# A change to a kernel

A Trainium2 kernel in raw Bass. Each change is traced through the code before it is run; then its result is given, and at the end why.

## The inputs

From the reference program:

~~~python
D_MODEL = 1024
BATCH = 1
SEQ = 1024
DEPTH = 1
N_META = 16
D_MIX = D_MODEL
LRU_WIDTH = D_MIX // 2
LRU_HEADS = 8
LRU_HEAD_DIM = LRU_WIDTH // LRU_HEADS
LRU_CONV = 4
LRU_C = 8.0
MLA_HEADS = 8
QK_NOPE = 64
QK_ROPE = 32
QK_DIM = QK_NOPE + QK_ROPE
V_DIM = (D_MIX - LRU_WIDTH) // MLA_HEADS
Q_LORA = 256
KV_LORA = 128
ROPE_THETA = 10000.0
Q_BLOCK = 128
D_FF = 2816
FFN_CONV = 3
EPS = 1e-6
NEG_INF = -1e30
IN_COLS = 2 * LRU_WIDTH + Q_LORA + KV_LORA + QK_ROPE
kernel_name = "hymba_rglru_mla_convglu_encoder"
_drawn_inputs = setup_inputs
def setup_inputs(seed: int = 0) -> dict:
    key = jax.random.key(seed)
    ks = jax.random.split(key, 32)
    f32 = jnp.float32
    def nrm(k, shape, fan_in):
        return jax.random.normal(k, shape, f32) * (fan_in ** -0.5)
    def gain(k, shape):
        return 1.0 + 0.02 * jax.random.normal(k, shape, f32)
    L = DEPTH
    a0 = jax.random.uniform(ks[10], (L, 2, LRU_WIDTH), f32, 0.9, 0.999)
    return {
        "x": jax.random.normal(ks[0], (BATCH, SEQ, D_MODEL), f32),
        "meta_tokens": jax.random.normal(ks[1], (N_META, D_MODEL), f32),
        "norm_mix_g": gain(ks[2], (L, D_MODEL)),
        "w_in": nrm(ks[3], (L, D_MODEL, IN_COLS), D_MODEL),
        "conv_lru_w": nrm(ks[4], (L, LRU_CONV, LRU_WIDTH), LRU_CONV),
        "conv_lru_b": 0.01 * jax.random.normal(ks[5], (L, LRU_WIDTH), f32),
        "lru_w_a": nrm(ks[6], (L, 2, LRU_HEADS, LRU_HEAD_DIM, LRU_HEAD_DIM), LRU_HEAD_DIM),
        "lru_b_a": 0.1 * jax.random.normal(ks[7], (L, 2, LRU_WIDTH), f32),
        "lru_w_x": nrm(ks[8], (L, 2, LRU_HEADS, LRU_HEAD_DIM, LRU_HEAD_DIM), LRU_HEAD_DIM),
        "lru_b_x": 0.1 * jax.random.normal(ks[9], (L, 2, LRU_WIDTH), f32),
        "lru_lambda": jnp.log(a0) - jnp.log1p(-a0),
        "lru_gate_g": gain(ks[11], (L, LRU_WIDTH)),
        "q_latent_g": gain(ks[12], (L, Q_LORA)),
        "w_uq": nrm(ks[13], (L, Q_LORA, MLA_HEADS * QK_DIM), Q_LORA),
        "kv_latent_g": gain(ks[14], (L, KV_LORA)),
        "w_ukv": nrm(ks[15], (L, KV_LORA, MLA_HEADS * (QK_NOPE + V_DIM)), KV_LORA),
        "q_norm_g": gain(ks[16], (L, QK_DIM)),
        "k_norm_g": gain(ks[17], (L, QK_DIM)),
        "mla_out_g": gain(ks[18], (L, MLA_HEADS * V_DIM)),
        "w_out": nrm(ks[19], (L, D_MIX, D_MODEL), D_MIX),
        "norm_ffn_g": gain(ks[20], (L, D_MODEL)),
        "w_ffn_up": nrm(ks[21], (L, D_MODEL, 2 * D_FF), D_MODEL),
        "conv_ffn_w": nrm(ks[22], (L, FFN_CONV, D_FF), FFN_CONV),
        "conv_ffn_b": 0.01 * jax.random.normal(ks[23], (L, D_FF), f32),
        "w_ffn_down": nrm(ks[24], (L, D_FF, D_MODEL), D_FF),
    }
def setup_inputs(seed=0):
    import zlib
    import numpy as np
    out = dict(_drawn_inputs(seed))
    spreads = {}
    factors = {'lru_b_a': 4.846,
     'lru_b_x': 3.138,
     'lru_gate_g': 5.191,
     'q_latent_g': 5.53,
     'kv_latent_g': 3.043,
     'q_norm_g': 5.045,
     'k_norm_g': 5.48,
     'mla_out_g': 5.512,
     'norm_ffn_g': 5.176,
     'conv_ffn_b': 8.0}
    for name, (base, spread) in spreads.items():
        noise = np.random.default_rng([zlib.crc32(name.encode()), seed]).standard_normal(out[name].shape)
        drawn = base * np.exp(spread * noise) if base else spread * noise
        out[name] = __import__('jax').numpy.asarray(drawn.astype(out[name].dtype))
    for name, factor in factors.items():
        out[name] = (out[name] * factor).astype(out[name].dtype)
    return out
~~~

## The kernel

This version passes the check below. Parts that the changes do not touch are left out, as marked.

~~~python
from contextlib import ExitStack
import numpy as np
import concourse.bass as bass
from concourse import mybir
F32 = mybir.dt.float32
F32R = mybir.dt.float32r
ACT = mybir.ActivationFunctionType
ALU = mybir.AluOpType
AX = mybir.AxisListType
P = 128
D = 1024
KD = D // P
META = 16
SEQ = 1024
T = META + SEQ
XT = SEQ // P
NT = XT + 1
# ... lines 18 to 21 left out
HEADS = 8
NOPE, ROPE = 64, 32
QK = NOPE + ROPE
VD = 64
QL, KVL = 256, 128
FF = 2816
NFF = FF // P
EPS = 1e-6
CH = [(0, 348), (348, 346), (694, 346)]
WORD = 4
def token_rows(i):
    return (P, META + P * i) if i < XT else (META, 0)
# ... lines 34 to 40 stand in the diff
class Place:
    BASE = 16512
    def __init__(self, nc):
        self.nc = nc
    def __call__(self, name, at, shape, dtype=F32, parts=P):
        words = int(np.prod(shape))
# ... lines 47 to 53 left out
def f32(ap):
    return ap.bitcast(F32)
def chain(eng, sem):
    n = [0]
    def link(ins):
        n[0] += 1
        ins.then_inc(sem, 1)
        eng.wait_ge(sem, n[0])
    return link
def split_products(nc, out, w_h, w_l, x_h, x_l, first, last):
    nc.tensor.matmul(out, w_h, x_h, start=first, stop=False)
    nc.tensor.matmul(out, w_h, x_l, start=False, stop=False)
    return nc.tensor.matmul(out, w_l, x_h, start=False, stop=last)
# ... lines 67 to 71 left out
    at = M_SMALL
# ... lines 73 to 81 left out
def mix_phase(nc, place, con, yl, cq, kpe_fm, psum, dram, sem):
    at = M_A
# ... lines 84 to 98 left out
    X = [place(f"lru_x{d}", at + T * (4 + d), (T,)) for d in range(2)]
    S = [place(f"lru_s{d}", at + T * (6 + d), (T,)) for d in range(2)]
# ... lines 101 to 105 left out
    par = con["par"]
# ... lines 107 to 114 left out
    for kind, f in order:
# ... lines 116 to 123 left out
    def bank(u):
        return psum[at_unit[u] % 8]
# ... lines 126 to 136 left out
        kind, f = tiles[n]
        eng.wait_ge(sem["unit_done"], at_unit[(kind, f, 2)] + 1)
    with nc.Block() as block:
        @block.sync
        def _(sp):
            sp.dma_start(par, dram["par"]).then_inc(sem["par_in"], 16)
# ... lines 143 to 162 left out
            for n, name in enumerate(["ident", "gqk", "rope_c", "rope_s"]):
                sp.dma_start(con[name], dram[name]).then_inc(sem["con_in"], 16)
# ... lines 165 to 167 left out
        def _(pool):
            link = chain(pool, sem["pool_link"])
            nc.gpsimd.memset(con["ones"], 1.0).then_inc(sem["ones"], 1)
            nc.gpsimd.memset(xpad[:, 0:2], 0.0).then_inc(sem["pads"], 1)
            nc.gpsimd.memset(xpad[:, T + 2:T + 3], 0.0).then_inc(sem["pads"], 1)
            def split_w(n):
# ... lines 174 to 179 left out
                nc.gpsimd.tensor_tensor(w_l[n % 2][:, :, 0:cols], raw, f32(w_h[n % 2][:, :, 0:cols]),
                                        ALU.subtract).then_inc(sem["w_split"], 1)
# ... lines 182 to 219 left out
        def _(act):
# ... lines 221 to 230 left out
            nc.scalar.activation(con["lam_t"][:, 1, :], con["lam_t"][:, 0, :], ACT.Exp, scale=-1.0).then_inc(sem["lam_e"], 1)
# ... lines 232 to 261 left out
        def _(dve):
            link = chain(dve, sem["dve_link"])
            dve.wait_ge(sem["par_in"], 16)
            for k in range(KD):
# ... lines 266 to 272 left out
                else:
                    dve.wait_ge(sem["x_acc"], k)
                    nc.vector.tensor_tensor(acc, acc, sq[k % 2], ALU.add).then_inc(sem["x_acc"], 1)
            link(nc.vector.tensor_scalar(con["hb"], par[:, COLS["gate_b"]:COLS["gate_b"] + 4 * LF], 0.5, None, ALU.mult))
            lt = con["lam_t"]
# ... lines 278 to 293 left out
            nc.vector.tensor_scalar(con["sp4n"], s, -LRU_C / 2, None, ALU.mult).then_inc(sem["lam_done"], 1)
            def variance(c):
                c0, cn = CH[c]
                wait_unit(dve, ("s", 0, c))
                nc.vector.tensor_scalar(rb[:, c0:c0 + cn], bank(("s", 0, c))[:, 0:cn], 1.0 / D, EPS,
                                        ALU.mult, ALU.add).then_inc(sem["unit_read_dve"], 1)
# ... lines 300 to 328 left out
            def recurrence(f):
# ... lines 330 to 335 left out
                for d in range(2):
# ... lines 337 to 339 left out
                    if d == 0:
                        nc.vector.tensor_tensor_scan(S[0], A[0], X[0], 0.0, ALU.mult, ALU.add).then_inc(sem["scanned"], 1)
                    else:
                        nc.vector.tensor_tensor_scan(S[1][:, ::-1], A[1][:, ::-1], X[1][:, ::-1], 0.0,
                                                     ALU.mult, ALU.add).then_inc(sem["scanned"], 1)
# ... lines 345 to 374 left out
        def _(pe):
# ... lines 376 to 392 left out
            for kind, f in order:
# ... lines 394 to 404 left out
                elif kind == "G":
                    pe.wait_ge(sem["gw_split"], 1)
                    pe.wait_ge(sem["xc_lo"], f + 1)
                    for u in units:
                        if u[:2] != ("G", f):
                            continue
                        _, _, d, w, c = u
                        c0, cn = CH[c]
                        m = 4 * f + 2 * d + w
                        wait_bank(pe, u)
                        split_products(nc, bank(u)[:, 0:cn], gw_h[:, m, :], gw_l[:, m, :], xc_h[:, c0:c0 + cn],
                                       xc_l[:, c0:c0 + cn], True, True).then_inc(sem["unit_done"], 1)
                else:
# ... lines 418 to 423 stand in the diff
def qkv_phase(nc, place, con, cq, kpe_fm, qk, v, bank, dram, sem):
    at = M_2
    c_h = place("c_h", at, (3, T), F32R); at += 3 * T
    c_l = place("c_l", at, (3, T), F32R); at += 3 * T
    NQ, NKV = HEADS * QK, HEADS * (NOPE + VD)
    uq_h = place("uq_h", at, (2, NQ), F32R); at += 2 * NQ
# ... lines 430 to 457 stand in the diff
            sp.dma_start(uq_raw, dram["w_uq"].rearrange("(k p) n -> p k n", p=P)).then_inc(sem["uq_in"], 16)
# ... lines 459 to 611 stand in the diff
                    cols = slice(b * NKV // 2, (b + 1) * NKV // 2)
                    ins = split_products(nc, kv_ps(i)[0:n, cols], c_h[:, 2, tok(i)], c_l[:, 2, tok(i)],
                                         ukv_h[:, cols], ukv_l[:, cols], True, True)
                ins.then_inc(sem["kv_mm"], 1)
M_YM = 53208 - (KD // 2) * (SEQ + 2) - 8
M_YM -= M_YM % 8
SLOTS = NT
def attention_phase(nc, place, con, qk, v, ym, bank, dram, sem):
    at = M_2
    q_h = [place(f"q_h{b}", at + T * b, (T,), F32R, QK + 1) for b in range(2)]; at += 2 * T
    q_l = [place(f"q_l{b}", at + T * b, (T,), F32R, QK) for b in range(2)]; at += 2 * T
    k_h = [place(f"k_h{b}", at + T * b, (T,), F32R, QK + 1) for b in range(2)]; at += 2 * T
    k_l = [place(f"k_l{b}", at + T * b, (T,), F32R, QK) for b in range(2)]; at += 2 * T
# ... lines 625 to 643 left out
    ident, ones = con["ident"], con["ones"]
# ... lines 645 to 669 left out
    def side_of(j):
        n = number[j]
        return bank([6, 7, 0, 1, 2, 3][n % 6] if n < first else 6 + (n - first) % 2, 1)
    def before(j):
        n = number[j]
        if n < first:
            return jobs[n - 6:n - 5] if n >= 6 else []
        return jobs[n - 2:n - 1] if n > first else jobs[n - 2:n]
    def hi_upto(j):
        return sum(HIGH.get(i[0], 0) for i in jobs[:number[j]])
# ... lines 680 to 685 stand in the diff
        return ym[half_of(h), h // 2, 0:SEQ]
    def rows(g):
        return P if g % SLOTS < XT else META
    G = HEADS * SLOTS
    def summed(g):
        return XT * (g // SLOTS) + max(g % SLOTS, 1)
    with nc.Block() as block:
        @block.sync
        def _(sp):
            sp.dma_start(sel, dram["sel"]).then_inc(sem["sel_in"], 16)
            for h in range(HEADS):
# ... lines 697 to 701 left out
            sp.wait_ge(sem["x_in"], 16 * HEADS)
# ... lines 703 to 705 left out
        def _(pool):
# ... lines 707 to 716 left out
            for h in range(HEADS + 1):
                for s in range(SLOTS):
                    g = SLOTS * h + s
                    n = rows(g)
                    if g < G:
                        pool.wait_ge(sem["e_full"], g + 1)
                        e = e_f[g % 3]
                        if s == 1:
                            if h >= 2:
                                pool.wait_ge(sem["side_done"], number[("l", h - 2)] + 1)
                            if h >= 1:
                                pool.wait_ge(sem["e_summed"], summed(g - 2))
                            nc.gpsimd.tensor_tensor(es[h % 2], e_f[(g - 1) % 3], e, ALU.add).then_inc(sem["e_summed"], 1)
                        elif s > 1:
                            if h >= 1 and s == 3:
                                pool.wait_ge(sem["o_sum"], h)
                            pool.wait_ge(sem["e_summed"], summed(g - 1))
                            nc.gpsimd.tensor_tensor(es[h % 2][0:n], es[h % 2][0:n], e[0:n], ALU.add)\
                              .then_inc(sem["e_summed"], 1)
                    if h >= 1 and s == 2:
                        pool.wait_ge(sem["o_hi"], h)
                        pool.wait_ge(sem["o_low"], h)
                        pool.wait_ge(sem["e_summed"], summed(min(g, G - 1)))
                        y = y_of(h - 1)
                        nc.gpsimd.tensor_tensor(y, y, o_lo[half_of(h - 1)], ALU.add).then_inc(sem["o_sum"], 1)
        @block.scalar
        def _(act):
            def job(j):
                kind, h = j
                b = h % 2
                side = side_of(j)
                if kind in HIGH or kind in BY_ACT:
                    act.wait_ge(sem["side_done"], number[j] + 1)
# ... lines 750 to 759 stand in the diff
                    ins = nc.scalar.activation(x_e.rearrange("p t h c -> p (t h) c")[:, :, 0:2],
                                               side[:, 0:NT * NX].rearrange("p (n c) -> p n c", c=2), ACT.Copy)
                elif kind == "xo":
                    ins = nc.scalar.activation(x_v[0:VD, 0, :], side[VD:P, 0:2 * NX], ACT.Copy)
                elif kind == "r":
                    if h:
                        act.wait_ge(sem["row_in"], 16 * h)
                    nc.scalar.activation(r_row, side[0:XT, 0:P], ACT.Copy, scale=-1.0).then_inc(sem["side_read_act"], 1)
# ... lines 768 to 778 left out
                ins.then_inc(sem["side_hi"], 1)
            act.wait_ge(sem["b_set"], 4)
            for h, s in steps:
                g = SLOTS * h + s
                if h >= 1 and s == 2:
# ... lines 784 to 786 left out
                    nc.scalar.activation(o_lo[half_of(h - 1)], o_ps[VD:P], ACT.Copy).then_inc(sem["o_low"], 1)
# ... lines 788 to 791 left out
                if 0 <= g < G:
                    n = rows(g)
                    act.wait_ge(sem["s_done"], g + 1)
                    if g >= 3:
                        act.wait_ge(sem["e_summed"], summed(g - 3))
                        act.wait_ge(sem["e_lo"], 2 * (g - 2))
                        act.wait_ge(sem["pv_done"], g - 2)
                    nc.scalar.activation(e_f[g % 3][0:n], s_ps(g)[0:n], ACT.Exp, scale=SCALE).then_inc(sem["e_full"], 1)
                    nc.scalar.activation(e_h[g % 3][0:n], s_ps(g)[0:n], ACT.Exp, scale=SCALE).then_inc(sem["e_hi"], 1)
# ... lines 801 to 808 left out
        def _(dve):
            link = chain(dve, sem["dve_link3"])
            n_hi = [0]
            def job(j):
# ... lines 813 to 815 left out
                if kind in HIGH:
                    n_hi[0] += HIGH[kind]
                    dve.wait_ge(sem["side_hi"], n_hi[0])
                elif kind not in BY_ACT:
                    dve.wait_ge(sem["side_done"], number[j] + 1)
# ... lines 821 to 832 stand in the diff
                elif kind == "am":
                    s3 = side[:, 0:XT * META].rearrange("p (i n) -> p i n", n=META)
                    link(nc.vector.tensor_reduce(mx3[:, 2 * XT:3 * XT], s3, AX.X, ALU.max))
                    wait_read(dve, ("a15", h))
                    ins = nc.vector.tensor_reduce(mx_all, mx3.rearrange("p (c t) -> p t c", c=3), AX.X, ALU.max)
                elif kind == "l":
                    ins = nc.vector.reciprocal(rl, side[:, 0:2 * XT].rearrange("p (i t) -> p i t", t=2)[:, :, 0])
                elif kind == "rt":
                    ins = nc.vector.tensor_tensor(rl_r[32:32 + XT], side[0:XT, 0:P], f32(rl_r[0:XT]), ALU.subtract)
# ... lines 842 to 850 left out
                elif kind == "xo":
                    link(nc.vector.tensor_tensor(x_v[0:VD, 1, :], side[0:VD, 0:2 * NX], x_v[0:VD, 0, :], ALU.add))
                    x4 = x_v[0:VD, 1, :].rearrange("p (h w c) -> p h w c", w=2, c=2)
# ... lines 854 to 862 left out
            for h, s in steps:
                g = SLOTS * h + s
                if h >= 1 and s == 2:
                    dve.wait_ge(sem["pv_done"], SLOTS * h)
                    nc.vector.tensor_copy(y_of(h - 1), o_ps[0:VD]).then_inc(sem["o_hi"], 1)
# ... lines 868 to 870 left out
                def low_half(c):
                    cs = slice(512 * c, 512 * c + 512)
                    nc.vector.tensor_tensor(e_l[(g - 1) % 2][0:n, cs], e_f[(g - 1) % 3][0:n, cs],
                                            f32(e_h[(g - 1) % 3][0:n, cs]), ALU.subtract).then_inc(sem["e_lo"], 1)
# ... lines 875 to 899 left out
        def _(pe):
            def tile_of(i):
                return slice(P * i, P * i + P) if i < XT else slice(SEQ, T)
            def job(j):
# ... lines 904 to 917 left out
                elif kind == "am":
                    pe.wait_ge(sem["side_hi"], hi_upto(j))
# ... lines 920 to 922 left out
                elif kind[0] == "a":
                    pe.wait_ge(sem["side_hi"], hi_upto(j))
# ... lines 925 to 961 left out
            def meta_pv(m):
                side = side_of(("xo", HEADS - 1))
                if m == 0:
                    wait_read(pe, ("xt", HEADS - 1))
# ... lines 966 to 975 left out
            def scores(g, c):
# ... lines 977 to 979 left out
                cs = slice(512 * c, 512 * c + 512)
# ... lines 981 to 991 left out
            def pv(g, c):
# ... lines 993 to 999 left out
                cs = slice(512 * c, 512 * c + 512)
# ... lines 1001 to 1021 left out
def out_phase(nc, place, con, yl, ym, h, hn_h, hn_l, bank, dram, sem):
    half = D // 2
    at = M_3
# ... lines 1025 to 1038 left out
    par, ident, ones = con["par"], con["ident"], con["ones"]
    stat = con["stat"].rearrange("p a b -> p (a b)")
    r_y, ss2, r2 = stat[:, 0:2 * NT], stat[:, 32:32 + NT], stat[:, 48:48 + NT]
    side = bank(6, 2)
# ... lines 1043 to 1053 left out
    with nc.Block() as block:
        @block.sync
        def _(sp):
# ... lines 1057 to 1069 left out
        def _(pool):
# ... lines 1071 to 1079 left out
        def _(act):
# ... lines 1081 to 1141 left out
        def _(dve):
# ... lines 1143 to 1170 left out
            def add_groups(u):
                c, i = units[u]
                n = rows(i)
                cs = slice(half * c, half * c + half)
# ... lines 1175 to 1210 left out
        def _(pe):
# ... lines 1212 to 1245 left out
def ffn_phase(nc, place, con, h, hn_h, hn_l, bank, dram, out, sem):
    at = M_3
# ... lines 1248 to 1258 left out
    at = M_YL
# ... lines 1260 to 1262 left out
    par = con["par"]
# ... lines 1264 to 1274 left out
    with nc.Block() as block:
        @block.sync
        def _(sp):
# ... lines 1278 to 1298 left out
        def _(pool):
            def low_up(t, e, first=False):
                pool.wait_ge(sem["up_hi"], t + 1)
                nc.gpsimd.tensor_tensor(up_l[e], up_raw, f32(up_h[e]), ALU.subtract).then_inc(sem["up_lo"], 1)
            def low_dn(t, e):
                pool.wait_ge(sem["dn_hi"], t + 1)
                nc.gpsimd.tensor_tensor(dn_l[e], dn_raw[e], f32(dn_h[e]), ALU.subtract).then_inc(sem["dn_lo"], 1)
# ... lines 1306 to 1314 left out
        def _(act):
            def high_up(t, e):
                act.wait_ge(sem["up_in"], 16 * t + 16)
                nc.scalar.activation(up_h[e], up_raw, ACT.Copy).then_inc(sem["up_hi"], 1)
            high_up(0, 0)
            high_up(1, 1)
            def group(g, down=True, more=True):
                for e in range(2):
# ... lines 1323 to 1333 left out
                    nc.scalar.activation(a_h[e], pr, ACT.Copy).then_inc(sem["a_hi"], 1)
                    act.wait_ge(sem["dn_in"][e], 16 * g + 16)
                    nc.scalar.activation(dn_h[e], dn_raw[e], ACT.Copy).then_inc(sem["dn_hi"], 1)
# ... lines 1337 to 1341 left out
        def _(dve):
# ... lines 1343 to 1346 left out
            def group(g, down=True):
                for e in range(2):
# ... lines 1349 to 1352 left out
                    nc.vector.tensor_scalar(cv, gs[:, 1:1 + SEQ], col("ffn_w", 3 * t), col("ffn_b", t),
                                            ALU.mult, ALU.add).then_inc(sem["conv_a"], 1)
                    dve.wait_ge(sem["conv_a"], 2 * t + 1)
                    nc.vector.scalar_tensor_tensor(out=cv, in0=gs[:, 2:2 + SEQ], scalar=col("ffn_w", 3 * t + 1), in1=cv,
                                                   op0=ALU.mult, op1=ALU.add).then_inc(sem["conv_a"], 1)
                    dve.wait_ge(sem["conv_a"], 2 * t + 2)
                    nc.vector.scalar_tensor_tensor(out=cv, in0=gs[:, 3:3 + SEQ], scalar=col("ffn_w", 3 * t + 2), in1=cv,
                                                   op0=ALU.mult, op1=ALU.add).then_inc(sem["conv2"], 1)
# ... lines 1361 to 1368 left out
                    nc.vector.tensor_tensor(a_l[e], pr, f32(a_h[e]), ALU.subtract).then_inc(sem["a_lo"], 1)
            def add_down(g):
                for u in range(NU):
# ... lines 1372 to 1376 left out
                    nc.vector.tensor_tensor(r, bank(5 + u % 3), r, ALU.add).then_inc(sem["dn_read"], 1)
# ... lines 1378 to 1380 left out
        def _(pe):
            def up(g, e, first):
# ... lines 1383 to 1386 left out
                for k in range(KD):
                    for c in range(3):
                        cs = slice(third * c, third * c + third)
# ... lines 1390 to 1394 left out
                for k in range(KD):
                    for c in range(2):
                        cs = slice(2 + 512 * c, 2 + 512 * c + 512)
# ... lines 1398 to 1400 left out
            def down(g):
# ... lines 1402 to 1404 left out
                for u in range(NU):
                    i, c = divmod(u, 2)
                    ts, cs = slice(P * i, P * i + P), slice(512 * c, 512 * c + 512)
                    if u >= 3:
                        pe.wait_ge(sem["dn_read"], NU * g + u - 2)
                    for e in range(2):
                        ins = split_products(nc, bank(5 + u % 3), a_h[e][:, ts], a_l[e][:, ts], dn_h[e][:, cs],
                                             dn_l[e][:, cs], e == 0, e == 1)
# ... lines 1413 to 1416 left out
                up(g, 1, False)
            def first(g):
                up(g, 0, True)
                up(g, 1, False)
            over_groups(pe, first, group, group)
            down(GROUPS - 1)
# ... lines 1423 to 1429 stand in the diff
up_in up_hi up_lo dn_hi dn_lo gate_mm up_mm gate_read conv_a conv2 silu prod a_hi a_lo dn_mm dn_read stored
dve_link5""".split()
def build(nc, dram, out):
    with ExitStack() as ctx:
        place = Place(nc)
        con = constants(place)
        sem = {n: ctx.enter_context(nc.semaphore(n)) for n in SEMS}
# ... lines 1437 to 1440 left out
        all_banks = ctx.enter_context(nc.psum_tensor("banks", [P, 8 * 512], F32))
        def bank(b, n=1):
            return all_banks[:, 512 * b:512 * (b + n)]
        yl = place("y_lru", M_YL, (LF, T))
        cq = place("cq", M_CQ, (3, T))
        kpe = place("kpe_fm", M_KPE, (T,), parts=ROPE)
        xpad = place("xpad", M_KPE, (T + 3,))
        mix_phase(nc, place, con, yl, cq, (kpe, xpad), [bank(b) for b in range(8)], dram, sem)
        qk = place("qk", M_QK, (NT, 2 * HEADS * QK))
        v = place("v", M_V, (NT, HEADS * 2 * VD), F32R)
        qkv_phase(nc, place, con, cq, kpe, qk, v, bank, dram, sem)
        ym = place("y_mla", M_YM, (KD // 2, SEQ + 2))
        attention_phase(nc, place, con, qk, v, ym, bank, dram, sem)
# ... lines 1454 to 1456 left out
        out_phase(nc, place, con, yl, ym, h, hn_h, hn_l, bank, dram, sem)
        ffn_phase(nc, place, con, h, hn_h, hn_l, bank, dram, out, sem)
def _pack(inputs):
    a = {k: np.ascontiguousarray(np.asarray(v)) for k, v in inputs.items()}
    h0 = np.concatenate([a["meta_tokens"], a["x"][0]], axis=0)
    def cols(v):
        v = v.reshape(-1, v.shape[-1] // P, P)
# ... lines 1464 to 1472 stand in the diff
        par[:, COLS[name]:COLS[name] + c.shape[1]] = c
    gw = np.zeros((P, LF, 2, 2, P), np.float32)
    for d in range(2):
        for w, name in enumerate(["lru_w_a", "lru_w_x"]):
            for h in range(8):
                o = 64 * (h % 2)
                gw[o:o + 64, h // 2, d, w, o:o + 64] = a[name][0, d, h]
    inv = (10000.0 ** (-np.arange(0, ROPE, 2, dtype=np.float32) / ROPE)).astype(np.float32)
    ang = np.arange(T, dtype=np.float32)[:, None] * inv[None, :]
    cos, sin = np.cos(ang), np.sin(ang)
# ... lines 1483 to 1487 left out
    gqk = np.broadcast_to(np.stack([a["q_norm_g"][0], a["k_norm_g"][0]])[None], (P, 2, QK))
# ... lines 1489 to 1517 left out
~~~

## The check

Each version is built for the chip and then run in the instruction-level simulator with its race detector on. The run must end, and the outputs must be finite and agree with the reference within bounds. A version can fail by a data race, a semaphore race, a deadlock, NaN or inf, wrong values, a read of memory that it has not written, or a refusal by the build. The simulator fills memory that was never written with NaN and refuses most reads of bytes that still belong to an earlier tile.

## Change 1, to the kernel above

~~~diff
--- before.py
+++ after.py
@@ -34,7 +34,7 @@
 COLS = {}
 _at = 0
 for _name, _n in [("mix_g", KD), ("conv_w", LF * TAPS), ("conv_b", LF), ("gate_b", LF * 4), ("lam", LF * 2),
-                  ("q_g", QL // P), ("kv_g", KVL // P), ("out_g", KD), ("ffn_w", NFF * 3), ("ffn_b", NFF)]:
+                  ("q_g", QL // P), ("kv_g", KVL // P), ("qk_g", 2), ("out_g", KD), ("ffn_w", NFF * 3), ("ffn_b", NFF)]:
     COLS[_name] = _at
     _at += _n
 NCOL = _at
@@ -418,6 +418,7 @@
                     project([(kind, f)], tiles.index((kind, f)))
 M_KPE = 53208 - (T + 8)
 M_CQ = M_KPE - 3 * T
+M_UQ = M_CQ - 2 * HEADS * QK - HEADS * (NOPE + VD)
 M_QK = M_A
 M_V = M_QK + NT * 2 * HEADS * QK
 M_2 = M_V + NT * HEADS * 2 * VD
@@ -430,28 +431,35 @@
     uq_l = place("uq_l", at, (2, NQ), F32R); at += 2 * NQ
     ukv_h = place("ukv_h", at, (NKV,), F32R); at += NKV
     ukv_l = place("ukv_l", at, (NKV,), F32R); at += NKV
-    csq = place("csq", at, (3, T)); at += 3 * T
-    uq_raw = place("uq_raw", at, (2, NQ))
-    kv1 = place("kvs1", at, (HEADS, NOPE + VD)); at += 2 * NQ
-    ukv_raw = place("ukv_raw", at, (NKV,)); at += NKV
-    sqs = place("squares", at, (1344,)); at += 1344
-    kvs = [place("kvs0", at, (HEADS, NOPE + VD)), kv1]; at += NKV
-    ra = place("rope_a", at, (2 * HEADS, ROPE)); at += 512
-    rp = place("rope_b", at, (2 * HEADS, ROPE)); at += 512
+    csq = place("csq", at, (3, T))
+    kvs = [place(f"kvs{b}", at + NKV * b, (HEADS, NOPE + VD)) for b in range(2)]
+    ra = place("rope_a", at + 2 * NKV, (2 * HEADS, ROPE))
+    rp = place("rope_b", at + 2 * NKV + 512, (2 * HEADS, ROPE)); at += 3 * T
+    sqs = place("squares", at, (1280,)); at += 1280
+    psq = place("kpe_sq", at, (NT, ROPE)); at += NT * ROPE
+    cg = place("rope_cg", at, (NT, 2, ROPE)); at += NT * 2 * ROPE
+    sg = place("rope_sg", at, (NT, 2, ROPE)); at += NT * 2 * ROPE
+    q_sb = [place(f"q_sb{b}", at + NQ * b, (NQ,)) for b in range(2)]; at += 2 * NQ
     assert at <= M_CQ, (at, M_CQ)
+    uq_raw = place("uq_raw", M_UQ, (2, NQ))
+    ukv_raw = place("ukv_raw", M_UQ + 2 * NQ, (NKV,))
+    assert M_UQ >= at - 2 * NQ
     qsq = sqs[:, 0:NQ].rearrange("p (h d) -> p h d", h=HEADS)
     ksq = sqs[:, NQ:NQ + HEADS * NOPE].rearrange("p (h d) -> p h d", h=HEADS)
-    psq = sqs[:, 1280:1280 + ROPE]
     par, ident, ones, stat = con["par"], con["ident"], con["ones"], con["stat"]
+    lt = con["lam_t"].rearrange("p a b -> p (a b)")
+    v_q, r_kv, v_pe = lt[:, 0:NT], lt[:, 16:16 + NT], lt[:, 32:32 + NT]
     half = ROPE // 2
-    q_ps = bank(0, 2).rearrange("p (b n) -> p b n", b=2)[:, :, 0:NQ // 2]
+    ST = 48
+    st_ps = bank(4, 1)[:, 0:NT * ST].rearrange("p (i n) -> p i n", n=ST)
+    def q_ps(i, b):
+        return bank([0, 1, 5][(2 * i + b) % 3])[:, 0:NQ // 2]
     def kv_ps(i):
         return bank(2 if i % 2 == 0 else 6, 2)
-    def st_ps(i):
-        return bank(4 + i % 2, 1)
     def tok(i):
         n, t0 = token_rows(i)
         return slice(t0, t0 + n)
+    PARTS = [(P, slice(0, XT)), (META, slice(XT, NT))]
     with nc.Block() as block:
         @block.sync
         def _(sp):
@@ -459,153 +467,185 @@
             sp.dma_start(ukv_raw, dram["w_ukv"]).then_inc(sem["ukv_in"], 16)
         @block.gpsimd
         def _(pool):
-            for k in range(3):
-                nc.gpsimd.tensor_tensor(csq[:, k, :], cq[:, k, :], cq[:, k, :], ALU.mult).then_inc(sem["csq"], 1)
+            nc.gpsimd.tensor_tensor(csq[:, 2, :], cq[:, 2, :], cq[:, 2, :], ALU.mult).then_inc(sem["csq"], 1)
             pool.wait_ge(sem["uq_hi"], 1)
             nc.gpsimd.tensor_tensor(uq_l, uq_raw, f32(uq_h), ALU.subtract).then_inc(sem["uq_lo"], 1)
-            pool.wait_ge(sem["ukv_hi"], 1)
-            nc.gpsimd.tensor_tensor(ukv_l, ukv_raw, f32(ukv_h), ALU.subtract).then_inc(sem["uq_lo"], 1)
+            g = con["gqk"][:, :, NOPE:QK].unsqueeze(1).broadcast_to((P, NT, 2, ROPE))
+            cs = con["rope_c"].unsqueeze(2).broadcast_to((P, NT, 2, ROPE))
+            sn = con["rope_s"].unsqueeze(2).broadcast_to((P, NT, 2, ROPE))
+            pool.wait_ge(sem["con_in"], 64)
+            nc.gpsimd.tensor_tensor(cg, cs, g, ALU.mult).then_inc(sem["tables"], 1)
+            nc.gpsimd.tensor_tensor(sg[:, :, :, 0:half], sn[:, :, :, 0:half], g[:, :, :, half:], ALU.mult)\
+              .then_inc(sem["tables"], 1)
+            nc.gpsimd.tensor_tensor(sg[:, :, :, half:], sn[:, :, :, half:], g[:, :, :, 0:half], ALU.mult)\
+              .then_inc(sem["tables"], 1)
+            pool.wait_ge(sem["tables"], 3)
+            pool.wait_ge(sem["st_mm"], 1)
             for i in range(NT):
                 n, _ = token_rows(i)
                 pool.wait_ge(sem["v_hi"], i + 1)
                 vt = v[0:n, i, :].rearrange("p (h d) -> p h d", h=HEADS)
                 nc.gpsimd.tensor_tensor(vt[:, :, VD:], kvs[i % 2][0:n, :, NOPE:], f32(vt[:, :, 0:VD]), ALU.subtract)\
                   .then_inc(sem["v_lo"], 1)
-                pool.wait_ge(sem["gained"], i + 1)
+                pool.wait_ge(sem["q_scaled"], i + 1)
+                pool.wait_ge(sem["k_scaled"], i + 1)
                 if i:
-                    pool.wait_ge(sem["roped"], 4 * i)
-                x = qk[0:n, i, :].rearrange("p (h d) -> p h d", d=QK)[:, :, NOPE:QK]
-                cs = con["rope_c"][0:n, i, :].unsqueeze(1).broadcast_to((n, 2 * HEADS, ROPE))
-                sn = con["rope_s"][0:n, i, :].unsqueeze(1).broadcast_to((n, 2 * HEADS, ROPE))
-                nc.gpsimd.tensor_tensor(ra[0:n], x, cs, ALU.mult).then_inc(sem["roped"], 1)
-                nc.gpsimd.tensor_tensor(rp[0:n, :, 0:half], x[:, :, half:], sn[:, :, 0:half], ALU.mult)\
+                    pool.wait_ge(sem["rope_done"], i)
+                x = qk[0:n, i, :].rearrange("p (g h d) -> p g h d", g=2, d=QK)[:, :, :, NOPE:QK]
+                ra4 = ra[0:n].rearrange("p (g h) d -> p g h d", g=2)
+                rp4 = rp[0:n].rearrange("p (g h) d -> p g h d", g=2)
+                ci = cg[0:n, i].unsqueeze(2).broadcast_to((n, 2, HEADS, ROPE))
+                si = sg[0:n, i].unsqueeze(2).broadcast_to((n, 2, HEADS, ROPE))
+                nc.gpsimd.tensor_tensor(ra4, x, ci, ALU.mult).then_inc(sem["roped"], 1)
+                nc.gpsimd.tensor_tensor(rp4[:, :, :, 0:half], x[:, :, :, half:], si[:, :, :, 0:half], ALU.mult)\
                   .then_inc(sem["roped"], 1)
-                nc.gpsimd.tensor_tensor(rp[0:n, :, half:], x[:, :, 0:half], sn[:, :, half:], ALU.mult)\
+                nc.gpsimd.tensor_tensor(rp4[:, :, :, half:], x[:, :, :, 0:half], si[:, :, :, half:], ALU.mult)\
                   .then_inc(sem["roped"], 1)
-                pool.wait_ge(sem["roped"], 4 * i + 3)
-                nc.gpsimd.tensor_tensor(x, ra[0:n], rp[0:n], ALU.add).then_inc(sem["roped"], 1)
         @block.scalar
         def _(act):
+            nc.scalar.activation(csq[:, 0, :], cq[:, 0, :], ACT.Square).then_inc(sem["csq_act"], 1)
             for k in range(3):
                 g = par[:, COLS["q_g"] + k:COLS["q_g"] + k + 1]
                 nc.scalar.activation(c_h[:, k, :], cq[:, k, :], ACT.Copy, scale=g).then_inc(sem["c_hi"], 1)
-            act.wait_ge(sem["uq_in"], 16)
-            nc.scalar.activation(uq_h, uq_raw, ACT.Copy).then_inc(sem["uq_hi"], 1)
-            act.wait_ge(sem["ukv_in"], 16)
-            nc.scalar.activation(ukv_h, ukv_raw, ACT.Copy).then_inc(sem["ukv_hi"], 1)
-            def kv_std(i):
+                if k == 1:
+                    act.wait_ge(sem["uq_in"], 16)
+                    nc.scalar.activation(uq_h, uq_raw, ACT.Copy).then_inc(sem["uq_hi"], 1)
+            act.wait_ge(sem["kv_var"], 2)
+            for n, ts in PARTS:
+                nc.scalar.activation(r_kv[0:n, ts], r_kv[0:n, ts], ACT.Sqrt).then_inc(sem["kv_std"], 1)
+            act.wait_ge(sem["st_mm"], 1)
+            for n, ts in PARTS:
+                nc.scalar.activation(psq[0:n, ts], st_ps[0:n, ts, 16:16 + ROPE], ACT.Square).then_inc(sem["pe_sq"], 1)
+            def head_std(i):
                 n, _ = token_rows(i)
-                act.wait_ge(sem["kv_var"], i + 1)
-                nc.scalar.activation(stat[0:n, i % 2, 1:2], stat[0:n, i % 2, 1:2], ACT.Sqrt).then_inc(sem["kv_std"], 1)
-            kv_std(0)
+                st = stat[0:n, i % 2]
+                act.wait_ge(sem["head_var"], 2 * i + 2)
+                nc.scalar.activation(st[:, 16:32], st[:, 16:32], ACT.Sqrt).then_inc(sem["head_std"], 1)
             for i in range(NT):
                 n, _ = token_rows(i)
-                st = stat[0:n, i % 2]
-                act.wait_ge(sem["q_mm"], i + 1)
+                if i >= 2:
+                    act.wait_ge(sem["q_scaled"], i - 1)
+                if i == 0:
+                    act.wait_ge(sem["uq_lo"], 1)
+                    act.wait_ge(sem["ukv_lo"], 1)
+                for b in range(2):
+                    act.wait_ge(sem["q_mm"], 2 * i + b + 1)
+                    nc.scalar.activation(q_sb[i % 2][0:n, b * NQ // 2:(b + 1) * NQ // 2], q_ps(i, b)[0:n], ACT.Copy)\
+                      .then_inc(sem["q_read"], 1)
                 if i:
-                    act.wait_ge(sem["summed"], 3 * i)
-                nc.scalar.activation(qsq[0:n].rearrange("p (b h) d -> p b (h d)", b=2), q_ps[0:n], ACT.Square)\
+                    act.wait_ge(sem["summed"], 2 * i)
+                    head_std(i - 1)
+                act.wait_ge(sem["q_read"], 2 * i + 2)
+                nc.scalar.activation(qsq[0:n].rearrange("p h d -> p (h d)"), q_sb[i % 2][0:n], ACT.Square)\
                   .then_inc(sem["squares"], 1)
                 act.wait_ge(sem["kv_mm"], i + 1)
-                act.wait_ge(sem["kv_rstd"], i + 1)
-                if i == 1:
-                    act.wait_ge(sem["uq_lo"], 2)
+                if i == 0:
+                    act.wait_ge(sem["kv_rstd"], 2)
                 if i >= 2:
                     act.wait_ge(sem["v_lo"], i - 1)
                     act.wait_ge(sem["k_scaled"], i - 1)
                 nc.scalar.activation(kvs[i % 2][0:n].rearrange("p h d -> p (h d)"), kv_ps(i)[0:n], ACT.Copy,
-                                     scale=st[:, 2:3]).then_inc(sem["kvs"], 1)
+                                     scale=r_kv[0:n, i:i + 1]).then_inc(sem["kvs"], 1)
                 act.wait_ge(sem["kvs"], i + 1)
                 nc.scalar.activation(ksq[0:n], kvs[i % 2][0:n, :, 0:NOPE], ACT.Square).then_inc(sem["squares"], 1)
-                nc.scalar.activation(psq[0:n], st_ps(i)[0:n, 32:32 + ROPE], ACT.Square).then_inc(sem["squares"], 1)
                 vt = v[0:n, i, :].rearrange("p (h d) -> p h d", h=HEADS)
                 nc.scalar.activation(vt[:, :, 0:VD], kvs[i % 2][0:n, :, NOPE:], ACT.Copy).then_inc(sem["v_hi"], 1)
-                if i + 1 < NT:
-                    kv_std(i + 1)
-                act.wait_ge(sem["head_var"], i + 1)
-                nc.scalar.activation(st[:, 16:32], st[:, 16:32], ACT.Sqrt).then_inc(sem["head_std"], 1)
+            head_std(NT - 1)
         @block.vector
         def _(dve):
             link = chain(dve, sem["dve_link2"])
+            nc.vector.tensor_tensor(csq[:, 1, :], cq[:, 1, :], cq[:, 1, :], ALU.mult).then_inc(sem["csq_dve"], 1)
+            dve.wait_ge(sem["ukv_in"], 16)
+            link(nc.vector.tensor_copy(ukv_h, ukv_raw))
+            nc.vector.tensor_tensor(ukv_l, ukv_raw, f32(ukv_h), ALU.subtract).then_inc(sem["ukv_lo"], 1)
             for k in range(3):
                 g = par[:, COLS["q_g"] + k:COLS["q_g"] + k + 1]
                 dve.wait_ge(sem["c_hi"], k + 1)
                 nc.vector.scalar_tensor_tensor(out=c_l[:, k, :], in0=cq[:, k, :], scalar=g, in1=f32(c_h[:, k, :]),
                                                op0=ALU.mult, op1=ALU.subtract).then_inc(sem["c_lo"], 1)
-            def latent_stats(i):
-                n, _ = token_rows(i)
-                dve.wait_ge(sem["st_mm"], i + 1)
-                link(nc.vector.tensor_scalar(stat[0:n, i % 2, 0:1], st_ps(i)[0:n, 0:1], EPS / QL, EPS * EPS,
-                                             ALU.mult, ALU.add))
-                nc.vector.tensor_scalar(stat[0:n, i % 2, 1:2], st_ps(i)[0:n, 2:3], 1.0 / KVL, EPS, ALU.mult, ALU.add)\
+            dve.wait_ge(sem["st_mm"], 1)
+            for n, ts in PARTS:
+                nc.vector.tensor_scalar(r_kv[0:n, ts], st_ps[0:n, ts, 2], 1.0 / KVL, EPS, ALU.mult, ALU.add)\
                   .then_inc(sem["kv_var"], 1)
-            def kv_rstd(i):
-                n, _ = token_rows(i)
-                dve.wait_ge(sem["kv_std"], i + 1)
-                nc.vector.reciprocal(stat[0:n, i % 2, 2:3], stat[0:n, i % 2, 1:2]).then_inc(sem["kv_rstd"], 1)
-            latent_stats(0)
-            kv_rstd(0)
-            for i in range(NT):
+            for n, ts in PARTS:
+                link(nc.vector.tensor_scalar(v_q[0:n, ts], st_ps[0:n, ts, 0], EPS / QL, EPS * EPS, ALU.mult, ALU.add))
+            dve.wait_ge(sem["kv_std"], 2)
+            for n, ts in PARTS:
+                nc.vector.reciprocal(r_kv[0:n, ts], r_kv[0:n, ts]).then_inc(sem["kv_rstd"], 1)
+            dve.wait_ge(sem["pe_sq"], 2)
+            for n, ts in PARTS:
+                link(nc.vector.tensor_reduce(v_pe[0:n, ts], psq[0:n, ts], AX.X, ALU.add))
+                link(nc.vector.tensor_scalar(v_pe[0:n, ts], v_pe[0:n, ts], QK * EPS, None, ALU.add))
+            def scale_q(i):
                 n, _ = token_rows(i)
                 st = stat[0:n, i % 2]
-                if i + 1 < NT:
-                    latent_stats(i + 1)
-                dve.wait_ge(sem["squares"], 3 * i + 1)
-                nc.vector.tensor_reduce(st[:, 16:24], qsq[0:n], AX.X, ALU.add).then_inc(sem["summed"], 1)
-                dve.wait_ge(sem["squares"], 3 * i + 3)
-                nc.vector.tensor_reduce(st[:, 24:32], ksq[0:n], AX.X, ALU.add).then_inc(sem["summed"], 1)
-                nc.vector.tensor_reduce(st[:, 3:4], psq[0:n], AX.X, ALU.add).then_inc(sem["summed"], 1)
-                if i + 1 < NT:
-                    kv_rstd(i + 1)
-                dve.wait_ge(sem["summed"], 3 * i + 3)
-                link(nc.vector.tensor_scalar(st[:, 4:5], st[:, 3:4], QK * EPS, None, ALU.add))
-                link(nc.vector.tensor_scalar(st[:, 16:24], st[:, 16:24], 1.0 / QK, st[:, 0:1], ALU.mult, ALU.add))
-                nc.vector.tensor_scalar(st[:, 24:32], st[:, 24:32], st[:, 4:5], 1.0 / QK, ALU.add, ALU.mult)\
-                  .then_inc(sem["head_var"], 1)
                 dve.wait_ge(sem["head_std"], i + 1)
                 link(nc.vector.reciprocal(st[:, 32:48], st[:, 16:32]))
-                x = qk[0:n, i, :].rearrange("p (h d) -> p h d", d=QK)
-                xq = x[:, 0:HEADS].rearrange("p (b h) d -> p b h d", b=2)
-                for b in range(2):
-                    rq = st[:, 32 + 4 * b:36 + 4 * b].unsqueeze(2).broadcast_to((n, 4, QK))
-                    ins = nc.vector.tensor_tensor(xq[:, b], q_ps[0:n, b].rearrange("p (h d) -> p h d", h=4), rq, ALU.mult)
-                    ins.then_inc(sem["q_scaled"], 1)
-                rk = st[:, 40:48].unsqueeze(2)
-                link(nc.vector.tensor_tensor(x[:, HEADS:, 0:NOPE], kvs[i % 2][0:n, :, 0:NOPE],
-                                             rk.broadcast_to((n, HEADS, NOPE)), ALU.mult))
-                kp = st_ps(i)[0:n, 32:32 + ROPE].unsqueeze(1).broadcast_to((n, HEADS, ROPE))
-                nc.vector.tensor_tensor(x[:, HEADS:, NOPE:QK], kp, rk.broadcast_to((n, HEADS, ROPE)), ALU.mult)\
+                x = qk[0:n, i, 0:NQ].rearrange("p (h d) -> p h d", d=QK)
+                nc.vector.tensor_tensor(x, q_sb[i % 2][0:n].rearrange("p (h d) -> p h d", d=QK),
+                                        st[:, 32:40].unsqueeze(2).broadcast_to((n, HEADS, QK)), ALU.mult)\
+                  .then_inc(sem["q_scaled"], 1)
+            def scale_k(i):
+                n, _ = token_rows(i)
+                x = qk[0:n, i, NQ:].rearrange("p (h d) -> p h d", d=QK)
+                rk = stat[0:n, i % 2, 40:48].unsqueeze(2)
+                nc.vector.tensor_tensor(x[:, :, 0:NOPE], kvs[i % 2][0:n, :, 0:NOPE], rk.broadcast_to((n, HEADS, NOPE)),
+                                        ALU.mult).then_inc(sem["k_nope"], 1)
+                kp = st_ps[0:n, i, 16:16 + ROPE].unsqueeze(1).broadcast_to((n, HEADS, ROPE))
+                nc.vector.tensor_tensor(x[:, :, NOPE:QK], kp, rk.broadcast_to((n, HEADS, ROPE)), ALU.mult)\
                   .then_inc(sem["k_scaled"], 1)
-                dve.wait_ge(sem["k_scaled"], i + 1)
-                dve.wait_ge(sem["q_scaled"], 2 * i + 2)
-                x4 = qk[0:n, i, :].rearrange("p (g h d) -> p g h d", g=2, h=HEADS)
-                gg = con["gqk"][0:n].unsqueeze(2).broadcast_to((n, 2, HEADS, QK))
-                nc.vector.tensor_tensor(x4, x4, gg, ALU.mult).then_inc(sem["gained"], 1)
+            def rope_sum(i):
+                n, _ = token_rows(i)
+                dve.wait_ge(sem["roped"], 3 * i + 3)
+                x = qk[0:n, i, :].rearrange("p (h d) -> p h d", d=QK)[:, :, NOPE:QK]
+                nc.vector.tensor_tensor(x, ra[0:n], rp[0:n], ALU.add).then_inc(sem["rope_done"], 1)
+            for i in range(NT + 2):
+                if i < NT:
+                    n, _ = token_rows(i)
+                    st = stat[0:n, i % 2]
+                    dve.wait_ge(sem["squares"], 2 * i + 1)
+                    nc.vector.tensor_reduce(st[:, 16:24], qsq[0:n], AX.X, ALU.add).then_inc(sem["summed"], 1)
+                if 1 <= i <= NT:
+                    scale_q(i - 1)
+                if i < NT:
+                    dve.wait_ge(sem["squares"], 2 * i + 2)
+                    nc.vector.tensor_reduce(st[:, 24:32], ksq[0:n], AX.X, ALU.add).then_inc(sem["summed"], 1)
+                    dve.wait_ge(sem["summed"], 2 * i + 2)
+                    nc.vector.tensor_scalar(st[:, 16:24], st[:, 16:24], 1.0 / QK, v_q[0:n, i:i + 1], ALU.mult, ALU.add)\
+                      .then_inc(sem["head_var"], 1)
+                    nc.vector.tensor_scalar(st[:, 24:32], st[:, 24:32], v_pe[0:n, i:i + 1], 1.0 / QK, ALU.add, ALU.mult)\
+                      .then_inc(sem["head_var"], 1)
+                if 1 <= i <= NT:
+                    scale_k(i - 1)
+                if i >= 2:
+                    rope_sum(i - 2)
         @block.tensor
         def _(pe):
+            pe.wait_ge(sem["csq_act"], 1)
+            pe.wait_ge(sem["csq_dve"], 1)
+            pe.wait_ge(sem["csq"], 1)
             pe.wait_ge(sem["con_in"], 64)
             for i in range(NT):
                 n, _ = token_rows(i)
-                if i == 0:
-                    pe.wait_ge(sem["csq"], 3)
-                if i >= 2:
-                    pe.wait_ge(sem["k_scaled"], i - 1)
-                st = st_ps(i)[0:n]
+                st = st_ps[0:n, i]
                 for k in range(2):
                     nc.tensor.matmul(st[:, 0:2], csq[:, k, tok(i)], ones[:, 0:2], start=k == 0, stop=k == 1)
                 nc.tensor.matmul(st[:, 2:4], csq[:, 2, tok(i)], ones[:, 0:2], start=True, stop=True)
-                nc.tensor.transpose(st[:, 32:32 + ROPE], kpe_fm[:, tok(i)], ident[0:ROPE, 0:ROPE]).then_inc(sem["st_mm"], 1)
-                if i == 0:
-                    pe.wait_ge(sem["c_lo"], 3)
-                    pe.wait_ge(sem["uq_lo"], 2)
-                if i:
-                    pe.wait_ge(sem["q_scaled"], 2 * i)
+                ins = nc.tensor.transpose(st[:, 16:16 + ROPE], kpe_fm[:, tok(i)], ident[0:ROPE, 0:ROPE])
+            ins.then_inc(sem["st_mm"], 1)
+            pe.wait_ge(sem["c_lo"], 3)
+            pe.wait_ge(sem["uq_lo"], 1)
+            pe.wait_ge(sem["ukv_lo"], 1)
+            for i in range(NT):
+                n, _ = token_rows(i)
                 for b in range(2):
+                    if 2 * i + b >= 3:
+                        pe.wait_ge(sem["q_read"], 2 * i + b - 2)
                     cols = slice(b * NQ // 2, (b + 1) * NQ // 2)
                     for k in range(2):
-                        ins = split_products(nc, q_ps[0:n, b], c_h[:, k, tok(i)], c_l[:, k, tok(i)],
+                        ins = split_products(nc, q_ps(i, b)[0:n], c_h[:, k, tok(i)], c_l[:, k, tok(i)],
                                              uq_h[:, k, cols], uq_l[:, k, cols], k == 0, k == 1)
-                ins.then_inc(sem["q_mm"], 1)
+                    ins.then_inc(sem["q_mm"], 1)
                 if i >= 2:
                     pe.wait_ge(sem["kvs"], i - 1)
                 for b in range(2):
@@ -680,6 +720,9 @@
     def wait_read(eng, j):
         same = [i for i in jobs[:number[j] + 1] if (i[0] in BY_ACT) == (j[0] in BY_ACT)]
         eng.wait_ge(sem["side_read_act" if j[0] in BY_ACT else "side_read_dve"], len(same))
+    gain = {w: con["par"][0:QK, COLS["qk_g"] + i:COLS["qk_g"] + i + 1] for i, w in enumerate("qk")}
+    def low(out, x, g, high):
+        return nc.vector.scalar_tensor_tensor(out=out, in0=x, scalar=g, in1=f32(high), op0=ALU.mult, op1=ALU.subtract)
     def half_of(h):
         return slice(VD * (h % 2), VD * (h % 2) + VD)
     def y_of(h):
@@ -750,10 +793,12 @@
                 if kind[:2] in ("tq", "tk"):
                     c = int(kind[2])
                     out = (q_h if kind[1] == "q" else k_h)[b]
-                    ins = nc.scalar.activation(out[0:QK, 512 * c:512 * c + 512], side[0:QK], ACT.Copy)
+                    ins = nc.scalar.activation(out[0:QK, 512 * c:512 * c + 512], side[0:QK], ACT.Copy,
+                                               scale=gain[kind[1]])
                 elif kind == "tm":
-                    nc.scalar.activation(q_h[b][0:QK, SEQ:T], side[0:QK, 0:META], ACT.Copy).then_inc(sem["side_hi"], 1)
-                    ins = nc.scalar.activation(k_h[b][0:QK, SEQ:T], side[0:QK, META:2 * META], ACT.Copy)
+                    nc.scalar.activation(q_h[b][0:QK, SEQ:T], side[0:QK, 0:META], ACT.Copy, scale=gain["q"])\
+                      .then_inc(sem["side_hi"], 1)
+                    ins = nc.scalar.activation(k_h[b][0:QK, SEQ:T], side[0:QK, META:2 * META], ACT.Copy, scale=gain["k"])
                 elif kind == "rt":
                     ins = nc.scalar.activation(rl_r[0:XT], side[0:XT, 0:P], ACT.Copy)
                 elif kind == "xt":
@@ -821,12 +866,10 @@
                 if kind[:2] in ("tq", "tk"):
                     cs = slice(512 * int(kind[2]), 512 * int(kind[2]) + 512)
                     hi, lo = (q_h[b], q_l[b]) if kind[1] == "q" else (k_h[b], k_l[b])
-                    ins = nc.vector.tensor_tensor(lo[:, cs], side[0:QK], f32(hi[0:QK, cs]), ALU.subtract)
+                    ins = low(lo[:, cs], side[0:QK], gain[kind[1]], hi[0:QK, cs])
                 elif kind == "tm":
-                    nc.vector.tensor_tensor(q_l[b][:, SEQ:T], side[0:QK, 0:META], f32(q_h[b][0:QK, SEQ:T]), ALU.subtract)\
-                      .then_inc(sem["q_low_meta"], 1)
-                    ins = nc.vector.tensor_tensor(k_l[b][:, SEQ:T], side[0:QK, META:2 * META], f32(k_h[b][0:QK, SEQ:T]),
-                                                  ALU.subtract)
+                    low(q_l[b][:, SEQ:T], side[0:QK, 0:META], gain["q"], q_h[b][0:QK, SEQ:T]).then_inc(sem["q_low_meta"], 1)
+                    ins = low(k_l[b][:, SEQ:T], side[0:QK, META:2 * META], gain["k"], k_h[b][0:QK, SEQ:T])
                 elif kind[0] == "a" and kind != "am":
                     i = int(kind[1:])
                     ins = nc.vector.tensor_reduce(mx3[:, i:i + 1], side, AX.X, ALU.max)
@@ -1423,7 +1466,7 @@
 SEMS = """par_in gw_in con_in x_hi x_sq x_lo x_acc ones pads w_split gw_split xc_hi xc_lo a_ready a_sq scanned gelu y_lru
 lam_e lam_done var std conv gate_in unit_done unit_read_act unit_read_dve var_lru sqrt_lru pool_link act_link dve_link
 uq_in ukv_in csq uq_hi ukv_hi uq_lo v_hi v_lo gained roped c_hi c_lo kv_var kv_std kv_rstd q_mm kv_mm st_mm squares
-summed kvs k_scaled q_scaled head_var head_std dve_link2
+summed kvs k_scaled q_scaled head_var head_std dve_link2 tables csq_act csq_dve pe_sq ukv_lo q_read k_nope rope_done
 sel_in b_set e_summed e_full e_hi e_lo es_lo es_hi side_done side_hi side_read_act side_read_dve s_done pv_done o_low
 o_sum y_mla xo_mm xo_low x_lo2 x_y x_exp q_low_meta dve_link3 o_hi x_max x_row_in x_in row_in x_prob
 wo_lo wo_hi res_in y_hi y_lo ysq ysum y_var y_std yss_mm wo_mm h_done h_sq h_var h_std hn hn_t hn_hi hn_lo dve_link4
@@ -1464,9 +1507,12 @@
         return v.transpose(1, 0, 2).reshape(-1, P).T
     par = np.zeros((P, NCOL), np.float32)
     gate_b = np.stack([a["lru_b_a"][0], a["lru_b_x"][0]], 1).reshape(4, LRU)
+    head_g = np.zeros((2, P), np.float32)
+    head_g[:, 0:NOPE] = np.stack([a["q_norm_g"][0], a["k_norm_g"][0]])[:, 0:NOPE]
+    head_g[:, NOPE:QK] = 1.0
     for name, v in [("mix_g", a["norm_mix_g"][0]), ("conv_w", a["conv_lru_w"][0]), ("conv_b", a["conv_lru_b"][0]),
                     ("gate_b", gate_b), ("lam", a["lru_lambda"][0]), ("q_g", a["q_latent_g"][0]),
-                    ("kv_g", a["kv_latent_g"][0]),
+                    ("kv_g", a["kv_latent_g"][0]), ("qk_g", head_g.reshape(-1)),
                     ("out_g", np.concatenate([a["lru_gate_g"][0], a["mla_out_g"][0]])),
                     ("ffn_w", a["conv_ffn_w"][0]), ("ffn_b", a["conv_ffn_b"][0])]:
         c = cols(v)
~~~

### Trace

**Step 1. The hunks in order.**
- COLS gains `("qk_g", 2)`, so NCOL grows by 2 and `out_g`, `ffn_w` and `ffn_b` shift by 2.
- `M_UQ` is new.
- The qkv_phase buffers are relaid: kvs, rope_a and rope_b lie over csq; kpe_sq, rope_cg, rope_sg and q_sb are new; uq_raw and ukv_raw move to M_UQ; v_q, r_kv and v_pe lie in `lam_t`.
- PSUM: st_ps is one bank (4) for nine tiles, q_ps rotates over banks 0, 1 and 5, kv_ps is unchanged.
- The Pool, ACT, DVE and PE programs are rewritten. New semaphores are tables, csq_act, csq_dve, pe_sq, ukv_lo, q_read, k_nope and rope_done; gained is no longer used.
- attention_phase applies `gain` in tq, tk and tm.
- SEMS and `_pack` change to match.

**Step 2. Space.** M_KPE = 53208-1048 = 52160, M_CQ = 49040, M_UQ = 49040-1536-1024 = 46480. From M_2 the new words are 6240 (c) + 3072 (uq) + 2048 (ukv) + 3120 (csq) + 1280 + 288 + 576 + 576 + 1536 = 18736. The old total was 20432 and passed `at <= M_CQ`. Since M_2 = M_A+23040, M_A is at most 5568 (the two par words could shift it a little, if at all). The new `at` is then at most about 47344, and at-1536 = 45808 <= 46480. Both asserts hold.

**Step 3. Does q_sb overwrite uq_raw while it is read?** q_sb may reach 47344, past 46480 but below ukv_raw at 48016. The readers of uq_raw are ACT (`uq_h`) and Pool (`uq_l`, after uq_hi). ACT at i = 0 has `act.wait_ge(sem["uq_lo"], 1)` before its first q_sb write. That line closes it.

**Step 4. Are kvs, ra and rp written over csq while PE reads it?** kvs takes 2048 words and ra and rp 512 each: 3072 <= 3120. PE reads csq for all nine tiles, and st_mm is incremented once, after the last transpose. kvs(0) waits for kv_rstd 2, which follows kv_std, kv_var and st_mm. Pool waits for `st_mm` 1 before its tile loop. The three csq writers signal csq_act, csq_dve and csq, and PE waits for each. The overlap is ordered.

**Step 5. st_ps.** 9*48 = 432 <= 512 columns, one bank. Each pair k = 0, 1 ends before the next start, and `first_mm` clears bits, not data, so earlier tiles survive. Tile 8 writes partitions 0-15, and PARTS reads only (P, 0:8) and (META, 8:9). No unwritten row is read.

**Step 6. Do two engines read bank 4 together?** DVE does two kv_var operations, then two v_q operations that read `st_ps[0:n, ts, 0]`. ACT waits for kv_var 2, does two Sqrt on r_kv, then reads `st_ps[0:n, ts, 16:16 + ROPE]` into psq. No wait puts v_q before psq: kv_var is already 2 when v_q starts. The Trainium skill's PSUM page states that ScalarE and VectorE reads of one bank and quadrant at once collide, reads against reads included. So the order is open. The reads share no written byte, so they are no ordinary data race. In time, v_q starts at once and is two tiny operations with one link between them, while ACT first runs two Sqrt, each of a couple of hundred cycles, possibly with a table load. An overlap is unlikely but not excluded. This stays open. Later `scale_k` reads bank 4 only after pe_sq 2, which ends ACT's reads.

**Step 7. q_ps rotation.** Index 3 (i=1, b=1) reuses bank 0 of index 0 and waits for q_read 1; index 17 waits for 15, which frees index 14 in the same bank. ACT waits for q_mm 2i+b+1, and PE increments once per b. This agrees.

**Step 8. DVE and ACT pipeline.** At i = 0, DVE waits for squares 1, sums, then squares 2, sums, summed 2, and gives head_var 2. At ACT i = 1: q_sb[1], summed 2, head_std(0) with head_var 2, qsq. DVE i = 1: squares 3, scale_q(0) on head_std 1, squares 4, scale_k(0). ACT i = 2 needs q_scaled 1, v_lo 1 and k_scaled 1; all come from DVE loop 1 or Pool tile 0. The middle trip i = 5 needs q_scaled 4 (loop 4) and k_scaled 4 (loop 4). At the end ACT does head_std(8) on head_var 18, and DVE loop 9 uses it. No cycle appears.

**Step 9. Pool.** Tile i waits for v_hi i+1, q_scaled i+1, k_scaled i+1 (DVE loop i+1) and rope_done i (rope_sum(i-1), also loop i+1, after scale_k(i)). rope_sum(i-1) needs roped 3i, from Pool tile i-1, whose waits end in loop i. The last, rope_sum(8), is in loop 10 with roped 27 = 9*3. ra and rp are not rewritten early, and x is replaced only after all three products.

**Step 10. Does the unwaited `k_nope` leave kvs exposed?** ACT overwrites kvs[i%2] on k_scaled i-1, the increment of the next DVE operation. The Trainium skill calls the VectorE queue strict FIFO, and has the next operation start after the pipe empties, so the earlier read is over. rk in scale_k comes from a linked reciprocal. The stat slot of tile i is reused at i+2 after q_scaled has passed through ACT, and its columns 24:48 after k_scaled has passed too.

**Step 11. lam_t.** `lt[:, 32:32 + NT]` needs at least 41 words. The size of lam_t is in lines left out, so this is not settled. Its old content serves only the mix phase as printed, with sp4n kept apart. v_q and v_pe are linked before use as pointer scalars; r_kv passes through kv_var, kv_std and kv_rstd.

**Step 12. Values.** `cols` turns head_g into two columns, q then k, with ones at rows 64-95. cg = cos*g; sg's first half is sn[0:half]*g[half:], multiplied with x[half:], which equals the old gain followed by rope. The low halves compute side*g minus the high half, matching ACT's scale. `low` has one PSUM input, which is legal. The variance terms keep their formulas: v_pe holds sum + QK*EPS, then 1/QK.

**Step 13. Removed waits.** gained had one waiter, which is removed. uq_lo has one increment and waits for 1; ukv_hi has no waiter left. PE gets ukv_h and ukv_l through ukv_lo, after the link. The tables wait for con_in 64 and are gated by tables 3. These agree.

**Step 14. Weighing.** No certain fault was found. The riskiest overlay, csq under kvs, is closed by kv_rstd 2. The remaining doubts are the unordered v_q and psq reads of bank 4, which would count as a bank conflict if the check judges reads by order alone, and the unseen size of lam_t. The forecast is a pass, with B as the main alternative.

Verdict before the run: it passes the check (chance of passing: 72 in 100).

### Result

The version failed with a data race.

~~~text
PsumBankConflict: PSUM bank conflict (core 0): Activation READ(banks) and the earlier DVE READ(banks) both use PSUM bank 4, partitions 0-31, and nothing orders them: the earlier instruction is DVE instruction #144 and engine Activation is only synchronized with DVE instructions through #143.
Prior Instruction I-2188 : DVE TensorScalarPtr out=[dt.float32@lam_t_58_set:[[48, 128], [1, 8]]] in=[dt.float32@banks_set+2048:[[4096, 128], [48, 8]], 0.00000000390625, 0.000000000001] op0=AluOpType.mult reverse0=False op1=AluOpType.add reverse1=False apply_transpose=False is_tensor_scalar_addr=False is_scalar_tensor_tensor=False is_tensor_tensor_scan=False negate_second_output=False  update:S[dve_link2]++1
Current Instruction I-2021 : ACT Activation wait:S[st_mm]>=1 out=[dt.float32@kpe_sq_1915_set:[[288, 128], [1, 256]]] in=[dt.float32@banks_set+2064:[[4096, 128], [48, 8], [1, 32]], 0, 1, 0] func=ActivationFunctionType.Square  update:S[pe_sq]++1
~~~

## Trying a fix

Step 6 found this. DVE #144 is the first `v_q` read of bank 4; ACT's `kpe_sq` Square is the other reader, covered only through #143, the second `kv_var` operation. A repair must put both `v_q` reads before the count that ACT already awaits.

~~~diff
--- before.py
+++ after.py
@@ -566,8 +566,8 @@
             dve.wait_ge(sem["st_mm"], 1)
             for n, ts in PARTS:
+                link(nc.vector.tensor_scalar(v_q[0:n, ts], st_ps[0:n, ts, 0], EPS / QL, EPS * EPS, ALU.mult, ALU.add))
+            for n, ts in PARTS:
                 nc.vector.tensor_scalar(r_kv[0:n, ts], st_ps[0:n, ts, 2], 1.0 / KVL, EPS, ALU.mult, ALU.add)\
                   .then_inc(sem["kv_var"], 1)
-            for n, ts in PARTS:
-                link(nc.vector.tensor_scalar(v_q[0:n, ts], st_ps[0:n, ts, 0], EPS / QL, EPS * EPS, ALU.mult, ALU.add))
             dve.wait_ge(sem["kv_std"], 2)
             for n, ts in PARTS:
~~~

With `v_q` first, `kv_var` 2 stands behind all four early DVE reads of bank 4, and ACT waits for it before `psq`. `scale_k` already follows `pe_sq` 2. Counts and space stay the same, and `v_q` needs only `st_mm`, so no cycle arises. The printed `lam_t` stride of 48 words covers the 41 needed. What remains is a fault hidden behind this one, perhaps in the overlays or the gain arithmetic. Chance of passing: 88 in 100.

The patched version passed the check.

The run confirms that the patched version, which was not run on a chip, passes the check. The patch cures the fault: `kv_var` 2 now stands behind both `v_q` reads. It gives up the freedom of ACT's two Sqrt operations on `r_kv` to start before `v_q` ends. The try's "must" was too strong: an ACT wait for `dve_link2` 3, the count of the change's second `v_q` link, ahead of `psq` would order these reads as well. In `qkv_phase` the printed code shows no other unordered pair of ScalarE and VectorE reads of bank 4: `scale_k` reads it after `pe_sq` 2.

## Why change 1 failed

The deciding rule, from the message and the Trainium skill's PSUM page, is that two engines on one bank and quadrant need ordering, reads against reads included. The page reports error 1004 and wrong data for overlapping reads. Before the change, `latent_stats` linked its first read before the operation that increments `kv_var`, and ACT's `kv_std` waited for that count ahead of the `psq` Square.

The trace in hindsight. Step 6 found the exact pair, said "No wait puts v_q before psq" and cited the bank rule, then left it open as "unlikely but not excluded". It weighed durations where only order counts. Its remark that this is no ordinary data race was beside the point, because the check reports a bank conflict between reads as a data race. Step 14 then wrote "No certain fault was found" and forecast a pass.

The printed code already decided it: `link` increments only `dve_link2`, on which ACT does not wait, and both `kv_var` increments belong to operations issued before `v_q`. Step 6's "kv_var is already 2 when v_q starts" was itself too strong, since no wait stands between the second `kv_var` operation and `v_q`; what counts is that `kv_var` can reach 2 without `v_q`.

Step 10 stated one of its reasons for `k_nope`, the emptied pipe, too firmly. The VectorE page that it draws on says that a next operation that is not held starts earlier, so the emptied pipe is weaker support than stated; the strict FIFO still supports the step. The patched version keeps those lines; its pass settles nothing about the chip.

Step 11's doubt is resolved by the message: `lam_t` shows a row of 48 words, and 32 + 9 = 41 fits.

To carry over. When two engines use one PSUM bank and quadrant, for reads or writes, check that waits order each access by one against each access by the other, in either direction, directly or through other waits. An increment by an operation issued before a later access does not cover that access, however short it is.
